# A change to a kernel

A Trainium2 kernel in raw Bass. Each change is traced through the code before it is run; then its result is given, and at the end why.

## The inputs

From the reference program:

~~~python
D_MODEL = 1024
BATCH = 1
SEQ = 256
DEPTH = 2
N_EVEN = (DEPTH + 1) // 2
N_ODD = DEPTH // 2
POOL_WINDOWS = (2, 4, 8, 16)
POOL_GROUPS = 4
POOL_WIDTH = D_MODEL // 2
POOL_GDIM = POOL_WIDTH // POOL_GROUPS
SGU_GROUPS = 4
SGU_WIDTH = D_MODEL // 2
SGU_GDIM = SGU_WIDTH // SGU_GROUPS
SGU_CHUNK = 128
EVEN_IN = POOL_WIDTH + 2 * SGU_WIDTH
EVEN_MIX = POOL_WIDTH + SGU_WIDTH
NSA_HEADS = 8
NSA_KV_GROUPS = 2
NSA_HPG = NSA_HEADS // NSA_KV_GROUPS
NSA_HEAD_DIM = 64
NSA_WIDTH = NSA_HEADS * NSA_HEAD_DIM
NSA_KV_WIDTH = NSA_KV_GROUPS * NSA_HEAD_DIM
CMP_BLOCK = 32
CMP_STRIDE = 16
CMP_HIDDEN = 128
SEL_BLOCK = 64
SEL_TOPK = 16
WINDOW = 512
Q_BLOCK = 128
FORCE_SCORE = 1.0e4
ROPE_THETA = 500000.0
ROPE_DIM = NSA_HEAD_DIM // 4
RET_HEADS = 4
RET_HEAD_DIM = 128
RET_WIDTH = RET_HEADS * RET_HEAD_DIM
RET_CHUNK = 128
RET_THETA = 10000.0
ODD_IN = NSA_WIDTH + 6 * NSA_KV_WIDTH + 3 * NSA_HEADS + 4 * RET_WIDTH
ODD_MIX = NSA_WIDTH + RET_WIDTH
NEG_INF = -1.0e30
N_MOD = 9
def setup_inputs(seed=0):
    out = dict(first_inputs(seed))
    for name, value in second_inputs(seed + 1).items():
        if name != "x":
            out[name + "_2"] = value
    return out
def setup_inputs(seed=0):
    import zlib
    import numpy as np
    out = dict(_drawn_inputs(seed))
    spreads = {}
    factors = {'ev_sgu_ln_g': 2.706,
     'ev_sgu_ln_b': 6.956,
     'od_cmp_k_pos': 8.0,
     'norm_g_2': 4.208,
     'da_subln_2': 8.0,
     'ga_q_norm_2': 8.0,
     'ga_k_norm_2': 8.0}
    for name, (base, spread) in spreads.items():
        noise = np.random.default_rng([zlib.crc32(name.encode()), seed]).standard_normal(out[name].shape)
        drawn = base * np.exp(spread * noise) if base else spread * noise
        out[name] = __import__('jax').numpy.asarray(drawn.astype(out[name].dtype))
    for name, factor in factors.items():
        out[name] = (out[name] * factor).astype(out[name].dtype)
    return out
~~~

## The kernel

This version passes the check below. Parts that the changes do not touch are left out, as marked.

~~~python
from collections import namedtuple
from contextlib import ExitStack
import numpy as np
import concourse.bass as bass
from concourse import mybir
P = 128
D = 1024
KD = D // P
T = 256
T2 = 2 * T
F = 2816
KF = F // P
# ... lines 13 to 15 left out
NADA = 9 * D // 256
NEG = -1.0e30
LAMBDA_INIT = 0.2
GU, DOWN = 2 * 11, 16
def SEG(blocks):
    return blocks, BLK, 2
# ... lines 22 to 29 stand in the diff
def plan():
    loads, done, ada = [0] * SLOTS, 0, 0
    starts = []
    for seg, (blocks, size, tiles) in enumerate(SEGMENTS):
        starts.append(len(SIZES))
        for b in range(blocks):
# ... lines 36 to 41 left out
            ORDER.append(("w", seg, n))
            if b == 1:
                for j in range(FILL.get(seg, 0)):
                    slot = (n + 1 + j % 2) % SLOTS
                    loads[slot] += 1
                    ORDER.append(("ada", ada, slot, loads[slot], len(ADA_SEG) + 1))
                    ADA_SEG[ada] = seg
                    ada += 1
        GEMV_AT[seg] = ada
        ada += GEMV.get(seg, 0)
    return starts
# ... lines 53 to 59 stand in the diff
def lin(table, n, i):
    return table[n] if isinstance(i, int) else i * (table[n + SLOTS] - table[n]) + table[n]
VEC_COLS = {}
_at = 0
for _name, _n in [("mix_pre", 16), ("mix_post", 16), ("ffn_pre", 16), ("ffn_post", 16), ("norm_g", 96),
                  ("pool_scale", 4), ("sgu_g", 4), ("sgu_b", 4), ("gn_g", 4), ("subln", 1), ("q_norm", 1),
                  ("k_norm", 1), ("ada_b", 144), ("c", 16), ("eps6", 1), ("eps5", 1), ("f_nsa", 1),
# ... lines 67 to 73 left out
for _name, _n in [("mask", 128), ("mask_c", 30), ("decay", 4 * 256), ("count", 64)]:
# ... lines 75 to 78 left out
def SEGS():
    n = {"L0": 4, "L1": 8, "L2": 14}.get(STOP)
    return SEGMENTS if n is None else SEGMENTS[:n] + [(2, SEGMENTS[n][1])]
Mark = namedtuple("Mark", "sem n")
def build(nc, A, out):
    fp32, f32r, i32 = mybir.dt.float32, mybir.dt.float32r, mybir.dt.int32
    ACT, ALU, AX = mybir.ActivationFunctionType, mybir.AluOpType, mybir.AxisListType.X
    MUL, ADD, SUB = ALU.mult, ALU.add, ALU.subtract
    ds = bass.ds
    with ExitStack() as ctx:
# ... lines 89 to 100 left out
        ACC = sb("acc", [P, T2])
        DIAG = sb("diag", [P, T2])
        VEC = sb("VEC", [P, NVEC])
        MOD = sb("MOD", [P, 144, 2])
# ... lines 105 to 110 left out
        BANK = [ctx.enter_context(nc.psum_tensor(f"bank{n}", [P, 512], fp32)) for n in range(8)]
# ... lines 112 to 119 left out
        def vec(name, a=0, n=None):
            at, size = VEC_COLS[name]
            return VEC[:, at + a:at + (size if n is None else a + n)]
# ... lines 123 to 140 left out
        def program(pe=None, act=None, dve=None, pool=None, sp=None):
            count = dict.fromkeys(names, 0)
            NV, NS, NT, NG = nc.vector, nc.scalar, nc.tensor, nc.gpsimd
            def up(name, n=1):
                count[name] += n
                return Mark(sems[name], count[name])
            def now(name):
                return Mark(sems[name], count[name])
            held_acc = [None]
            split = [0]
            def run(eng, blocks, unit, body, head=0):
                n, end = split[0], split[0] + blocks
                for _ in range(head):
                    body(0, n)
                    n += unit
                steps = (end - n - 2) // SLOTS
                if steps >= 2:
                    with eng.Fori(0, steps) as i:
                        for j in range(0, SLOTS, unit):
                            body(i, n + j)
                    n += SLOTS * steps
                while n < end:
                    body(0, n)
                    n += unit
            def load_weights():
                holds = [None] * SLOTS
                def load(slot, src, size, n_sem, n_count, dst_i=None):
                    if n_sem is not None:
                        sp.wait_ge(sems[n_sem], n_count)
                    sp.dma_start(RAW[slot][:, 0:size], src).then_inc(sems[f"w_in{slot}"], 16)
                stop = {"L0": 4, "L1": 8, "L2": 14}.get(STOP)
                n8 = nd = 0
                for seg, (blocks, size, tiles) in enumerate(SEGMENTS):
                    if stop is not None and seg > stop:
                        break
                    base = STARTS[seg]
                    src, at = (A["w_main"], n8) if size == BLK else (A["w_down"], nd)
                    if size == BLK:
                        n8 += blocks
                    else:
                        nd += blocks
                    def one(b):
                        slot = (base + b) % SLOTS
                        load(slot, src[at + b], size, *(holds[slot] or (None, 0)))
                        holds[slot] = ("tile_done", DONE[base + b])
                    for b in range(2):
                        one(b)
                    for x in ORDER:
                        if x[0] == "ada" and x[1] in FILLS[seg]:
                            slot = x[2]
                            load(slot, A["w_ada"][x[1]], BLK, *(holds[slot] or (None, 0)))
# ... lines 192 to 199 stand in the diff
                                sp.wait_ge(sems["ada_sum"], i * 32 * gemv + used)
                            src = A["w_ada"][ds(i * 2 * gemv + (GEMV_AT[seg] + gemv * t + h // 2), 1)].rearrange("a p n -> p (a n)")
                            sp.dma_start(HALVES[h % 2][:, :], src[:, h % 2 * (BLK // 2):(h % 2 + 1) * (BLK // 2)])\
# ... lines 203 to 212 stand in the diff
                            for j in range(SLOTS):
                                slot = (base + b + j) % SLOTS
                                sp.wait_ge(sems["tile_done"], lin(DONE, base + b + j - SLOTS, i))
                                sp.dma_start(RAW[slot][:, 0:size],
# ... lines 217 to 230 stand in the diff
                    act.wait_ge(sems[f"w_in{slot}"], lin(ARRIVED, n, i) * 16)
                    NS.activation(WHI[n % 2][:, 0:size], RAW[slot][:, 0:size], ACT.Copy).then_inc(sems["w_hi"], 1)
            def split_lo(i, n):
                if n < NBLK:
                    slot, size = n % SLOTS, SIZES[n]
# ... lines 236 to 274 left out
            def clear_sum(N):
                z = up("dve_step")
# ... lines 277 to 280 left out
            def add_square(i, s0, step, index, k, buf, N):
                first = isinstance(i, int) and not index
# ... lines 283 to 285 left out
                NV.tensor_tensor(YY[:, 0:N], YY[:, 0:N], SQ[buf][:, 0:N], ADD).then_inc(sems["sq_sum"], 1)
# ... lines 287 to 291 left out
                NV.tensor_tensor(GG[:, 0:N], GG[:, 0:N], DIAG[:, 0:N], ADD).then_inc(sems["gg_sum"], 1)
                dve.wait_ge(sems["hg"], i * step + (s0[1] + index + 1))
                NV.tensor_tensor(HG[:, 0:N], HG[:, 0:N], TMP[0][:, 0:N], ADD).then_inc(sems["hg_sum"], 1)
            def put_out(i, s0, step, index, dst, bank, buf, N, gains, k=None):
# ... lines 296 to 298 left out
                first = isinstance(i, int) and not index
# ... lines 300 to 312 left out
            def linear(blocks, N, dst, ready=(None,), gains=None, after=None, base=None):
                (n0, e0), s0 = base or here(), (count["sq"], count["sq_sum"], count["evac"])
                squares = gains is not None
                zero = clear_sum(N) if squares else None
                def at(i, n, per=2):
                    return 2 * (n - n0)
                if on(pe, None if ready[0] else after):
                    def body(i, n):
                        if n == n0 + 1 and isinstance(i, int) and ready[0] is not None:
                            return
                        pe.wait_ge(sems["w_lo"], lin(range(1, NBLK + 1), n, i))
                        banks = [BANK[2 * ((n - n0) % 2) + m] for m in range(2)]
                        if n - n0 >= 2:
                            pe.wait_ge(sems["evac"], i * 8 + (e0 + at(i, n) - 2))
                        if n == n0 and isinstance(i, int) and ready[0] is not None:
                            return first_blocks(N, n, ready, after)
                        for m in range(2):
                            three(banks[m], N, n, HN, m * P, KD, 2 * P).then_inc(sems["tile_done"], 1)
                    run(pe, blocks, 1, body, head=0 if base else 2)
                if on(act, now("gain") if squares and count["gain"] else None):
                    def body(i, n):
                        for m in range(2):
                            t = at(i, n) + m
                            act.wait_ge(sems["tile_done"], i * 8 + (DONE[n] - 1 + m))
                            put_out(i, s0, 8, t, dst[:, ds(i * 8 + t, 1), 0:N], BANK[2 * ((n - n0) % 2) + m], m, N, gains, t)
                        split_hi(i, n + 2)
                    run(act, blocks, 1, body, head=0 if base else 2)
                if on(dve, zero):
                    def body(i, n):
                        if squares:
                            for m in range(2):
                                add_square(i, s0, 8, at(i, n) + m, at(i, n) + m, m, N)
                        split_lo(i, n + 2)
                    run(dve, blocks, 1, body, head=0 if base else 2)
                split[0] += blocks
                for x in SUMS if squares else ():
                    up(x, 2 * blocks)
                return up("evac", 2 * blocks)
            def gemv_half(i, t, h, gemv, base):
                acc, dst = (t * gemv + h // 2) % 2, (ACC, DIAG)
                dve.wait_ge(sems[f"half_in{h % 2}"], i * 16 * 2 * gemv + 16 * (base + gemv * t + h // 2 + 1))
                if h % 2 == 0:
                    need = base + gemv * t + h // 2 - 1
                    if need > 0:
                        dve.wait_ge(sems["ada_red"], i * 2 * gemv + need)
                for k in range(4):
                    for s in range(2):
                        at = 16 * (base + gemv * t) + 8 * h + 2 * k + s
                        if at > 1:
                            dve.wait_ge(sems["ada_sum"], i * 32 * gemv + at - 1)
                        out, w, c = dst[acc][:, s * T:(s + 1) * T], HALVES[h % 2][:, k * T:(k + 1) * T], C[:, 4 * (h % 2) + k, s:s + 1]
                        if k == 0 and h % 2 == 0:
                            op = NV.tensor_scalar(out, w, c, None, MUL)
                        else:
                            op = NV.scalar_tensor_tensor(out, w, c, out, MUL, ADD)
                        op.then_inc(sems["ada_sum"], 1)
            def gemv_reduce(i, t, gemv, base):
                for a in range(gemv):
                    b = gemv * t + a
                    pe.wait_ge(sems["ada_sum"], i * 32 * gemv + 16 * (base + b + 1))
                    for m in range(2):
                        for s in range(2):
                            mm = NT.matmul(BANK[7][:, ds(i * 8 * gemv + (4 * b + 2 * m + s), 1)],
                                           (ACC, DIAG)[b % 2][:, s * T + m * P:s * T + (m + 1) * P], ones[:, 0:1],
                                           start=True, stop=True)
                    mm.then_inc(sems["ada_red"], 1)
            def adaln_gain(L, j, which, mods):
                at = (6 * L + 3 * which + j) * 2 * KD
                row, n = 3 * j + 1 + which, 2 * j + which
                mod = MOD[:, 72 * L + 8 * row:72 * L + 8 * row + 8, :]
                g = vec("norm_g", (6 * L + n) * KD, KD).unsqueeze(2).to_broadcast([P, KD, 2])
                done = up("gain")
                if on(dve, mods):
# ... lines 386 to 394 stand in the diff
                if planned and sp:
                    sp.wait_ge(*now("hn_hi"))
                    next(loader, None)
                if pe:
                    def body(i, n):
                        if n == n0:
# ... lines 401 to 416 stand in the diff
                            act.wait_ge(sems["tile_done"], i * 8 + (DONE[n] - 1 + m))
                            act.wait_ge(sems["g_lo"], i * 4 + (l0 + n - n0))
                            NS.activation(TMP[m][:, 0:N], BANK[m][:, 0:N], ACT.Silu).then_inc(sems["gate_read"], 1)
                        split_hi(i, n + 2)
                        act.wait_ge(sems["tile_done"], lin(DONE, n + 1, i))
                        split_hi(i, n + 3)
                        for m in range(2):
                            act.wait_ge(sems["up_done"], i * 4 + (u0 + n - n0 + m + 1))
                            NS.activation(G[0][:, ds(i * 4 + (n - n0 + m), 1), 0:N], TMP[m][:, 0:N], ACT.Copy)\
                                .then_inc(sems["g_hi"], 1)
# ... lines 427 to 438 stand in the diff
                            NV.tensor_tensor(TMP[m][:, 0:N], TMP[m][:, 0:N], BANK[2 + m][:, 0:N], MUL)\
                                .then_inc(sems["up_done"], 1)
                        split_lo(i, n + 3)
                        for m in range(2):
                            dve.wait_ge(sems["g_hi"], i * 4 + (h0 + n - n0 + m + 1))
# ... lines 444 to 467 stand in the diff
                    pe.wait_ge(*now("gate_read"))
                    pe.wait_ge(hidden.sem, hidden.n - 2)
                    def body(i, n):
                        m = (n - n1) // 2
                        if m >= 2 or not isinstance(i, int):
# ... lines 473 to 478 left out
                    run(pe, DOWN, 2, body, head=1)
                if on(act, hidden, now("gain") if count["gain"] else None):
                    NS.activation(SMALL[:, 47:48], vec("eps6"), ACT.Sqrt)
                    def body(i, n):
# ... lines 483 to 488 left out
                    run(act, DOWN, 2, body, head=1)
                if on(dve, zero):
                    def body(i, n):
# ... lines 492 to 495 left out
                    run(dve, DOWN, 2, body, head=1)
# ... lines 497 to 500 left out
            def on(eng, *marks):
                if eng is None:
                    return False
                for m in marks:
                    if m is not None:
                        eng.wait_ge(*m)
                return True
            def bcast(ap, *shape):
                return ap.to_broadcast([P, *shape])
            filling = {}
            def fill_begin(seg, bank, *free):
                filling.update(blocks=FILLS[seg], at=0, bank=BANK[bank], free=free)
            def fill(products):
                for _ in range(products):
                    block, tile, k = filling["at"] // 16, filling["at"] // 8, filling["at"] % 8
                    if block >= len(filling["blocks"]):
                        return
                    if pe:
                        slot, loads = ADA_AT[filling["blocks"][block]]
                        if filling["at"] == 0:
                            for m in (*filling["free"], silu_c):
                                if m is not None:
                                    pe.wait_ge(*m)
                        if filling["at"] % 16 == 0:
                            pe.wait_ge(sems[f"w_in{slot}"], 16 * loads)
                        col = k * 2 * P + (tile % 2) * P
                        mm = NT.matmul(filling["bank"][:, 2 * tile:2 * tile + 2], RAW[slot][:, col:col + P], C[:, k, :],
                                       start=k == 0, stop=k == KD - 1)
                        if filling["at"] % 16 == 15:
                            mm.then_inc(sems["ada_used"], 1)
                    filling["at"] += 1
            def fill_end():
# ... lines 533 to 537 left out
                tiles = slice(2 * filling["blocks"][0], 2 * filling["blocks"][0] + 2 * n)
                kept = up("ada_out")
                if on(dve, done):
                    NV.tensor_tensor(MOD[:, tiles, :], filling["bank"][:, 0:4 * n].rearrange("p (a s) -> p a s", s=2),
                                     vec("ada_b")[:, tiles].unsqueeze(2).to_broadcast([P, 2 * n, 2]), ADD).then_inc(kept.sem, 1)
                return kept
            def inverse_root(N, total, sums, at, *ready):
                c = N // P
                root, inv = up("root"), up("rstd")
                if on(act, total, *ready):
                    NS.activation(SMALL[:, at:at + c], sums, ACT.Sqrt, bias=vec("eps6"), scale=1.0 / D).then_inc(root.sem, 1)
# ... lines 549 to 568 left out
            def square_sum(c0, N, *ready):
# ... lines 570 to 584 left out
                total, kept = up("total", KD), up("dve_step")
                if on(dve, total):
                    NV.tensor_copy(SMALL[:, HH + c0 // P:HH + (c0 + N) // P], BANK[4][:, 0:N // P]).then_inc(kept.sem, 1)
                return kept
            def norms(N, post, n_pre, pre, ready, seg):
                fill_begin(seg, 7, *ready) if seg is not None else filling.update(blocks=[], at=0)
                if pe and count["ada_out"]:
                    pe.wait_ge(*now("ada_out"))
                if dve and count["gain"]:
                    dve.wait_ge(*now("gain"))
                known = ready[-1]
                if post:
# ... lines 597 to 605 left out
                    if pre:
# ... lines 607 to 609 left out
                        if on(dve, total):
# ... lines 611 to 613 left out
                            NV.scalar_tensor_tensor(hh, t1, 2.0, hh, MUL, ADD).then_inc(a3.sem, 1)
# ... lines 615 to 617 left out
                            NV.tensor_tensor(hh, hh, t2, ADD).then_inc(a5.sem, 1)
# ... lines 619 to 636 left out
                kept = fill_end()
                c0, r0, n0, h0, l0 = (count[x] for x in ("scaled", "resid", "normed", "hn_hi", "hn_lo"))
                if on(dve, *ready):
                    if post:
                        dve.wait_ge(*rs_y)
                    for j in range(KD + 4):
# ... lines 643 to 647 left out
                        if post and 0 <= k < KD:
                            dve.wait_ge(sems["scaled"], c0 + k + 1)
                            NV.tensor_tensor(H[:, k, 0:N], H[:, k, 0:N], TMP[k % 2][:, 0:N], ADD).then_inc(sems["resid"], 1)
# ... lines 651 to 660 left out
                        if k >= 0:
                            dve.wait_ge(sems["hn_hi"], h0 + k + 1)
# ... lines 663 to 669 left out
                if act:
                    for k in range(KD):
                        act.wait_ge(sems["normed"], n0 + k + 1)
# ... lines 673 to 677 left out
                        op.then_inc(sems["hn_hi"], 1)
# ... lines 679 to 683 left out
                return [[Mark(sems["hn_hi"], h0 + k + 1) for k in range(KD)],
                        [Mark(sems["hn_lo"], l0 + k + 1) for k in range(KD)], kept]
# ... lines 686 to 693 left out
            def rope(tiles, rot, cos, sin, *ready, banks=(4, 5, 6, 7)):
                free = [None] * len(banks)
                for j, t in enumerate(tiles):
                    b = j % len(banks)
                    bank = BANK[banks[b]]
                    turned = up("pe_step")
                    if on(pe, free[b], *ready):
                        NT.matmul(bank[:, 0:T], rot, t, start=True, stop=True).then_inc(turned.sem, 1)
                    part = up("dve_step")
                    if on(dve, turned):
                        NV.tensor_tensor(TMP[j % 2][:, 0:T], bank[:, 0:T], sin, MUL).then_inc(part.sem, 1)
                    free[b] = part
                    straight = up("dve_step")
                    if on(dve):
                        NV.tensor_tensor(t, t, cos, MUL).then_inc(straight.sem, 1)
                    done = up("dve_step")
                    if on(dve, straight):
                        NV.tensor_tensor(t, t, TMP[j % 2][:, 0:T], ADD).then_inc(done.sem, 1)
                return done
            def tile_norm(items, gain, factor, ready, eps=vec("eps6"), banks=(5, 6)):
# ... lines 714 to 734 left out
                def diagonal(j):
# ... lines 736 to 741 left out
                    if on(pe, diag, dones[b]):
                        NT.matmul(BANK[banks[b]][:, 0:N], ones, SQ[b][:, 0:N], start=True, stop=True).then_inc(spread.sem, 1)
                    spreads[b] = spread
                diagonal(0)
                for j in range(len(items) + 1):
                    if j + 1 < len(items):
                        diagonal(j + 1)
                    if j < len(items):
                        src, N, k = items[j]
                        done = up("dve_step")
                        if on(dve, spreads[j % 2]):
                            NV.scalar_tensor_tensor(src, src, gain(j), BANK[banks[j % 2]][:, 0:N], MUL, MUL).then_inc(done.sem, 1)
# ... lines 754 to 766 left out
            def by_token(src, dst, ready, free=None, banks=(4, 5)):
                last, marks = [free] * len(banks), []
                def step(g):
# ... lines 770 to 776 left out
                    kept = up("act_step")
                    if on(act, turned):
                        NS.activation(dst[:, j:j + n, :].rearrange("p a q -> p (a q)"), BANK[banks[b]][:, 0:n * P], ACT.Copy).then_inc(kept.sem, 1)
# ... lines 780 to 788 left out
            if act:
                act.dma_start(VEC[:, :], A["vec"]).then_inc(in_vec.sem, 16)
                act.dma_start(H[:, :, 0:T], A["x0"][:, :, 0:T]).then_inc(in_h.sem, 16)
                act.dma_start(H[:, :, T:T2], A["x0"][:, :, T:T2]).then_inc(in_ctx.sem, 16)
            loader = load_weights() if sp else None
# ... lines 794 to 797 left out
            if on(act, in_vec):
                NS.activation(SMALL[:, 48:64], vec("c"), ACT.Silu).then_inc(silu_c.sem, 1)
# ... lines 800 to 808 left out
            def pre(L, j, seqs=2):
                return [(T * s, T, lambda k, s=s: column(GA, ((L * 6 + j) * KD) * 2 + s, 2, k), lambda k, s=s: MOD[:, 72 * L + 24 * j + k, s:s + 1])
                        for s in range(seqs)]
            def post(L, j, seqs=2):
                return [(T * s, T, lambda k, s=s: column(GA, ((L * 6 + 3 + j) * KD) * 2 + s, 2, k), None) for s in range(seqs)]
            piece = carve()
            Z = piece(12, T)
# ... lines 816 to 819 left out
            VT = piece(8, P)
# ... lines 821 to 828 left out
            z = linear(6, T, Z, x, after=x[2])
# ... lines 830 to 832 left out
            if on(pool, in_tab):
                NG.affine_select(out=SGUW, in_=SGUW, compare_op=ALU.is_ge, fill=0.0, base=0,
# ... lines 835 to 839 left out
            for g in range(4):
                a = Z[:, g, :]
                src, w = a, 1
                for level in range(g + 1):
                    dst = (W1, W2)[level % 2]
                    s1, s2 = up("dve_step"), up("dve_step")
                    if on(dve, last):
                        NV.tensor_copy(dst[:, 0:w], src[:, 0:w]).then_inc(s1.sem, 1)
                        NV.tensor_tensor(dst[:, w:T], src[:, w:T], src[:, 0:T - w], ADD).then_inc(s2.sem, 1)
                    src, w, last = dst, 2 * w, s2
                d1, d2, d3 = up("dve_step"), up("dve_step"), up("dve_step")
                if on(dve, last):
                    NV.scalar_tensor_tensor(DIFF[:, g, w:T], src[:, w:T], 1.0 / w, a[:, w:T], MUL, SUB).then_inc(d1.sem, 1)
                    dve.wait_ge(*in_tab)
                    NV.tensor_tensor(DIFF[:, g, 0:w], src[:, 0:w], COUNT[:, g, 0:w], MUL).then_inc(d2.sem, 1)
# ... lines 855 to 861 stand in the diff
                scaled = up("act_step")
                if on(act, pooled):
                    NS.activation(DIFF[:, g, :], BANK[g][:, 0:T], ACT.Copy, scale=vec("pool_scale", g, 1)).then_inc(scaled.sem, 1)
                mixed = keep_split(DIFF[:, g, :], g, slice(0, T), scaled)
            V = Z[:, 8:12, :]
            def feature_sum(src, b, m0):
                s1, s2, s3, tot = up("dve_step"), up("dve_step"), up("dve_step"), up("pe_step")
                if on(dve, m0):
                    NV.tensor_tensor(W1, src[:, 0, :], src[:, 1, :], ADD).then_inc(s1.sem, 1)
                    NV.tensor_tensor(W2, src[:, 2, :], src[:, 3, :], ADD).then_inc(s2.sem, 1)
                    dve.wait_ge(*s2)
                    NV.tensor_tensor(W1, W1, W2, ADD).then_inc(s3.sem, 1)
# ... lines 874 to 876 left out
            fill(8)
            tot = feature_sum(V, 4, act_uv)
            fill(16)
# ... lines 880 to 882 left out
            cen = up("dve_step")
            if on(dve, mu):
                NV.tensor_tensor(V, V, DIAG[:, 0:T].unsqueeze(1).to_broadcast([P, 4, T]), SUB).then_inc(cen.sem, 1)
# ... lines 886 to 889 left out
            fill(24)
            root = up("act_step")
            if on(act, tot):
                NS.activation(DIAG[:, 0:T], BANK[5][:, 0:T], ACT.Sqrt, bias=vec("eps5"), scale=1.0 / 512).then_inc(root.sem, 1)
            inv = up("dve_step")
            if on(dve, root):
                NV.reciprocal(DIAG[:, 0:T], DIAG[:, 0:T]).then_inc(inv.sem, 1)
            nrm = up("dve_step")
            if on(dve, inv):
                NV.tensor_tensor(V, V, DIAG[:, 0:T].unsqueeze(1).to_broadcast([P, 4, T]), MUL).then_inc(nrm.sem, 1)
            aff = up("dve_step")
            if on(dve, nrm):
                for g in range(4):
                    op = NV.tensor_scalar(Z[:, 8 + g, :], Z[:, 8 + g, :], vec("sgu_g", g, 1), vec("sgu_b", g, 1), MUL, ADD)
                op.then_inc(aff.sem, 1)
            vt = all_by_token([Z[:, 8 + g, c * P:(c + 1) * P] for g in range(4) for c in range(2)], VT, aff)
            for g in range(4):
                mm_done = up("pe_step")
                if on(pe, vt, sguw, mixed):
# ... lines 909 to 912 left out
                if on(dve, mm_done):
                    NV.tensor_tensor(DIFF[:, g, :].rearrange("p (c t) -> p c t", c=2), BANK[g][:, 0:T].rearrange("p (c t) -> p c t", c=2),
                                     SGUB[:, g, :].unsqueeze(1).to_broadcast([P, 2, P]), ADD).then_inc(b1.sem, 1)
# ... lines 916 to 927 left out
            Z = piece(28, T)
# ... lines 929 to 935 left out
            COSN, SINN, COSR, SINR = (piece(T) for _ in range(4))
# ... lines 937 to 947 left out
            first = here()
            z1 = linear(5, T, Z, x, after=x[2])
# ... lines 950 to 953 left out
            for f, cos, sin in (("f_nsa", COSN, SINN), ("f_ret", COSR, SINR)):
                m = [up("dve_step") for _ in range(11)]
                if on(dve, posf):
# ... lines 957 to 961 left out
                    NV.tensor_scalar(ang, ACC[:, 0:T], vec(f), None, MUL).then_inc(m[0].sem, 1)
                    dve.wait_ge(*m[0])
                    NV.tensor_scalar(q, ang, 1.0 / (2 * np.pi), 12582912.0, MUL, ADD).then_inc(m[1].sem, 1)
                    dve.wait_ge(*m[1])
                    NV.tensor_scalar(q, q, -12582912.0, None, ADD).then_inc(m[2].sem, 1)
                    for j, c in enumerate((C1, C2, C3)):
                        dve.wait_ge(*m[2 + j])
                        NV.scalar_tensor_tensor(ang, q, -c, ang, MUL, ADD).then_inc(m[3 + j].sem, 1)
                    dve.wait_ge(*m[5])
                    NV.tensor_scalar(sin, ang, PI, -PI, ALU.min, ALU.max).then_inc(m[6].sem, 1)
                    NV.tensor_scalar(cos, ang, 0.5 * np.pi, None, ADD).then_inc(m[7].sem, 1)
# ... lines 973 to 975 left out
                    NV.tensor_tensor(cos, cos, q, ADD).then_inc(m[9].sem, 1)
# ... lines 977 to 988 left out
            ROT = (vec("rot_nsa"), COSN, SINN)
            roped = rope([Z[:, t, :] for t in (4, 6, 8)], *ROT, z1, vtok, banks=(5, 6, 7))
            z2 = linear(2, T, Z, base=first)
            roped = rope([Z[:, t, :] for t in range(4)], *ROT, z1, roped)
# ... lines 993 to 1018 left out
            ROT = (vec("rot_ret"), COSR, SINR)
            z3 = linear(1, T, Z, base=first)
            roped = rope([Z[:, t, :] for t in range(10, 14)], *ROT, z2, roped, ge)
            blk = blocks_of(1, hid)
            z4 = linear(2, T, Z, base=first)
            hid, ge = hidden_of(1, blk, roped)
            roped = rope([Z[:, t, :] for t in range(14, 18)], *ROT, z3, roped, ge)
# ... lines 1026 to 1045 left out
            if on(dve, th):
                NV.tensor_scalar(GT, GT, 0.5, 0.5, MUL, ADD).then_inc(sg.sem, 1)
# ... lines 1048 to 1062 left out
            for it in range(len(units) + 3):
# ... lines 1064 to 1072 left out
                if 0 <= w < len(units):
                    j, qt, hf, n, h64 = parts(w)
                    b, head = w % 3, j + 4 * hf
                    m1, m2, m3 = up("dve_step"), up("dve_step"), up("dve_step")
                    if on(dve, probs[w], gates):
                        NV.reciprocal(small(S_CO, w), small(S_SUM, w)).then_inc(m1.sem, 1)
                        dve.wait_ge(*m1)
                        NV.tensor_tensor(small(S_CO, w), small(S_CO, w), GT[:, qt, 3 * head:3 * head + 3], MUL).then_inc(m2.sem, 1)
# ... lines 1081 to 1086 left out
                if u < len(units):
# ... lines 1088 to 1090 left out
                    if on(dve, sc, trans.get(u - 3)):
                        NV.scalar_tensor_tensor(PC[b], BANK[2][:, 0:15], 0.125, MASKC[:, qt, :], MUL, ADD).then_inc(m1.sem, 1)
                        NV.scalar_tensor_tensor(PB[b][:, :, 0:n], BANK[u % 2][:, :].rearrange("p (a n) -> p a n", a=2)[:, :, 0:n], 0.125,
                                                MASK[:, 2 * P - n:2 * P].unsqueeze(1).to_broadcast([P, 2, n]), MUL, ADD).then_inc(m2.sem, 1)
# ... lines 1095 to 1169 left out
            for hh in range(2):
# ... lines 1171 to 1175 left out
                if on(dve, tot):
                    NV.scalar_tensor_tensor(o2, BANK[4 + hh][:, :], -1.0 / P, o2, MUL, ADD).then_inc(cen.sem, 1)
# ... lines 1178 to 1189 left out
            def attend(unit_list, scale, V, PB, PT, neg_lam, ready, fills=0):
                exps, mult, trans, copied, pv, kept = {}, {}, {}, {}, {}, {}
# ... lines 1192 to 1195 left out
                for it in range(last + 3):
# ... lines 1197 to 1233 left out
                    if 0 <= x1 < last:
# ... lines 1235 to 1237 left out
                        if on(act, exps[x1], trans.get(x1 - 3)):
# ... lines 1239 to 1242 left out
                    if 0 <= w < last:
# ... lines 1244 to 1246 left out
                        if on(pe, mult[w], copied.get(w - 2)):
# ... lines 1248 to 1250 left out
                        if on(act, tr, pv.get(w - 2)):
                            NS.activation(PT[b][:, 0:nk], BANK[4 + b][:, 0:nk], ACT.Copy).then_inc(cp.sem, 1)
                        trans[w], copied[w] = tr, cp
                    fill(fills)
                    if r >= 0:
# ... lines 1256 to 1258 left out
                        if on(pe, copied[r], kept.get(r - 1)):
# ... lines 1260 to 1265 left out
                        pv[r], kept[r] = o, ke
# ... lines 1267 to 1269 left out
            Z = piece(24, T2)
            VTK = piece(32, P)
            PB = [piece(2, T2) for _ in range(3)]
            PT = [piece(T2) for _ in range(2)]
            CS = piece(2, T)
            LAM = piece(4, 64)
            in_tab = up("in_tab", 32)
            if on(act, y):
                act.dma_start(CS, A["tab_da"]).then_inc(in_tab.sem, 16)
                act.dma_start(LAM, A["da_lambda"]).then_inc(in_tab.sem, 16)
# ... lines 1280 to 1302 stand in the diff
                NV.tensor_tensor(LAM[:, 0, :], LAM[:, 0, :], LAM[:, 1, :], MUL).then_inc(l1.sem, 1)
                NV.tensor_tensor(LAM[:, 2, :], LAM[:, 2, :], LAM[:, 3, :], MUL).then_inc(l2.sem, 1)
                dve.wait_ge(*l2)
                NV.tensor_reduce(LP[:, 0:1], LAM[:, 0, :], AX, ADD)
                NV.tensor_reduce(LP[:, 1:2], LAM[:, 2, :], AX, ADD).then_inc(l3.sem, 1)
# ... lines 1308 to 1310 left out
            l4, l5 = up("dve_step"), up("dve_step")
            if on(dve, le):
                NV.tensor_tensor(LP[:, 4:5], LP[:, 3:4], LP[:, 2:3], SUB).then_inc(l4.sem, 1)
                dve.wait_ge(*l4)
                NV.tensor_scalar(LP[:, 5:6], LP[:, 4:5], -LAMBDA_INIT, None, ADD).then_inc(l5.sem, 1)
            both = (slice(0, 64), slice(64, P))
            units = [(Z[:, h, :], Z[:, 8 + h, :], h, qt * P, 0 if qt < 2 else T, both, h) for h in range(8) for qt in range(4)]
            o = attend(units, 0.125, lambda c, h: VTK[:, 16 * (h // 4) + 4 * c + h % 4, :], PB, PT, LP[:, 5:6], [roped, vt, l5])
            x = tile_norm([(Y[:, h, :], T2, h) for h in range(8)], lambda h: vec("subln"), 1.0 - LAMBDA_INIT, [o])
            y = linear(4, T2, Y, x, post(0, 1))
# ... lines 1321 to 1323 left out
            if STOP == "L2":
                return finish(sp, [now("resid")])
            y = ffn(T2, post(1, 0), x, None, 14)
            piece = carve()
            Z = piece(12, T2)
            VTK = piece(8, P)
            PB = [piece(2, T2) for _ in range(3)]
            PT = [piece(T2) for _ in range(2)]
            CS = piece(2, T)
# ... lines 1333 to 1336 left out
            first = here()
            z1 = linear(2, T2, Z, x)
            linear(1, T, Z, base=first)
            vt = all_by_token([Z[:, 2 + g, c * P:(c + 1) * P] for c in range(4) for g in range(2)], VTK, z1)
            z = linear(3, T, Z, base=first)
            nqk = tile_norm([(Z[:, t, :], T2, None) for t in (0, 1)] + [(Z[:, t, 0:T], T, None) for t in range(4, 12)],
                            lambda j: vec("k_norm" if j < 2 else "q_norm"), None, [z, vt])
            if dve:
                dve.wait_ge(*in_tab)
            roped = rope([Z[:, t, 0:T] for t in (0, 1, *range(4, 12))], vec("rot_ax"), CS[:, 0, :], CS[:, 1, :], nqk)
# ... lines 1347 to 1357 left out
        def finish(sp, res):
            if sp:
                for m in res:
                    sp.wait_ge(*m)
                sp.dma_start(out, H[:, :, 0:T]).then_inc(sems["stored"], 16)
                sp.wait_ge(sems["stored"], 16)
# ... lines 1364 to 1404 left out
def tables():
# ... lines 1406 to 1416 left out
    count = np.stack([1.0 / np.minimum(np.arange(16) + 1, 2 ** (g + 1)) for g in range(4)]).reshape(1, 64)
# ... lines 1418 to 1422 left out
    return dict(mask=mask, mask_c=np.ascontiguousarray(mask_c), row_ok=row_ok, decay=decay,
                count=np.tile(count, (P, 1)).astype(f32), f_nsa=f_nsa[:, None], f_ret=np.tile(inv, 2)[:, None])
def kernel(**inputs):
    import concourse.bacc as bacc
    from concourse.bass_utils import run_bass_kernel_spmd
    I = {k: np.asarray(v) for k, v in inputs.items()}
# ... lines 1429 to 1446 left out
    parts = dict(
# ... lines 1448 to 1451 left out
        ada_b=by_feature(I["ada_b_2"]),
# ... lines 1453 to 1480 left out
~~~

## The check

Each version is built for the chip and then run in the instruction-level simulator with its race detector on. The run must end, and the outputs must be finite and agree with the reference within bounds. A version can fail by a data race, a semaphore race, a deadlock, NaN or inf, wrong values, a read of memory that it has not written, or a refusal by the build. The simulator fills memory that was never written with NaN and refuses most reads of bytes that still belong to an earlier tile.

## Change 1, to the kernel above

~~~diff
--- before.py
+++ after.py
@@ -22,8 +22,8 @@
 FFN = [SEG(GU), (DOWN, DBLK, 1)]
 SEGMENTS = ([SEG(6), SEG(4)] + FFN + [SEG(14), SEG(4)] + FFN + FFN + [SEG(12), SEG(4)] + FFN
             + FFN + [SEG(6), SEG(4)] + FFN)
-FILL = {0: 2, 1: 8}
-GEMV, PER_PAIR = {8: 22, 12: 20, 14: 20}, 2
+FILL = {0: 2, 1: 6}
+GEMV, PER_PAIR = {8: 20, 10: 4, 12: 20, 14: 20}, {8: 2, 10: 1, 12: 2, 14: 2}
 assert sum(FILL.values()) + sum(GEMV.values()) == 2 * NADA
 SLOTS = 4
 SIZES, DONE, ARRIVED, ORDER, ADA_SEG, GEMV_AT = [], [], [], [], {}, {}
@@ -53,7 +53,7 @@
 STARTS = plan()
 NBLK = len(SIZES)
 GEMVS = {seg: sum(n for k, n in GEMV.items() if k < seg) for seg in GEMV}
-GAINS_AFTER = {8: [(0, 0, 1), (0, 1, 0), (0, 1, 1), (0, 2, 0)], 12: [(0, 2, 1), (1, 0, 0)],
+GAINS_AFTER = {8: [(0, 0, 1), (0, 1, 0)], 10: [(0, 1, 1), (0, 2, 0)], 12: [(0, 2, 1), (1, 0, 0)],
                14: [(1, 0, 1), (1, 1, 0), (1, 1, 1), (1, 2, 0), (1, 2, 1)]}
 FILLS = {seg: [x[1] for x in ORDER if x[0] == "ada" and ADA_SEG[x[1]] == seg] for seg in range(len(SEGMENTS))}
 ADA_AT = {x[1]: (x[2], x[3]) for x in ORDER if x[0] == "ada"}
@@ -192,8 +192,10 @@
                             holds[slot] = ("ada_used", x[4])
                     if stop is not None and seg == stop:
                         break
-                    gemv, planned = PER_PAIR, GEMV.get(seg, 0)
+                    gemv, planned = PER_PAIR.get(seg, 0), GEMV.get(seg, 0)
                     def halves(i, t):
+                        if t < 0:
+                            return
                         for h in range(2 * gemv if t * gemv < planned else 0):
                             used = 8 * (2 * (GEMVS[seg] + gemv * t) + h - 1)
                             if used > 0:
@@ -203,10 +205,10 @@
                                 .then_inc(sems[f"half_in{h % 2}"], 16)
                     for b in range(2, 6 if blocks > 4 else 4):
                         one(b)
-                        if planned and b == 3:
+                        if planned and b == 5:
                             yield
                         if b % 2:
-                            halves(0, b // 2 - 1)
+                            halves(0, b // 2 - 2)
                     b, steps = 6, (blocks - 6) // SLOTS
                     if steps >= 2:
                         with sp.Fori(0, steps) as i:
@@ -217,14 +219,16 @@
                                              src[ds(i * SLOTS + (at + b + j), 1)].rearrange("a p n -> p (a n)"))\
                                     .then_inc(sems[f"w_in{slot}"], 16)
                                 if j % 2:
-                                    halves(i, (b + j) // 2 - 1)
+                                    halves(i, (b + j) // 2 - 2)
                         b += SLOTS * steps
                         for j in range(SLOTS):
                             holds[(base + b - SLOTS + j) % SLOTS] = ("tile_done", DONE[base + b - SLOTS + j])
                     while b < blocks:
                         one(b)
+                        if b % 2:
+                            halves(0, b // 2 - 2)
                         b += 1
-                    halves(0, blocks // 2 - 1)
+                    halves(0, blocks // 2 - 2)
             def split_hi(i, n):
                 if n < NBLK:
                     slot, size = n % SLOTS, SIZES[n]
@@ -386,9 +390,19 @@
                     NV.scalar_tensor_tensor(GA[:, at:at + 2 * KD].rearrange("p (k s) -> p k s", s=2), mod, (0.5, 1.0, 0.5)[j] if which else 1.0, g,
                                             MUL if which else ADD, MUL).then_inc(done.sem, 1)
                 return done
+            def gemv_keep(seg):
+                blocks, first = GEMV[seg], 2 * GEMV_AT[seg]
+                up("ada_sum", 16 * blocks)
+                reduced, kept = up("ada_red", blocks), up("ada_out")
+                if on(dve, reduced):
+                    NV.tensor_tensor(MOD[:, first:first + 2 * blocks, :], BANK[7][:, 0:4 * blocks].rearrange("p (a s) -> p a s", s=2),
+                                     vec("ada_b")[:, first:first + 2 * blocks].unsqueeze(2).to_broadcast([P, 2 * blocks, 2]), ADD)\
+                        .then_inc(kept.sem, 1)
+                for L, j, which in GAINS_AFTER[seg]:
+                    adaln_gain(L, j, which, kept)
             SUMS = ("sq", "sq_sum", "gg", "gg_sum", "hg", "hg_sum")
             def ffn(N, gains, ready, after=None, seg=None):
-                gemv, planned = PER_PAIR, GEMV.get(seg, 0)
+                gemv, planned = PER_PAIR.get(seg, 0), GEMV.get(seg, 0)
                 n0 = split[0]
                 g0, u0, h0, l0 = (count[x] for x in ("gate_read", "up_done", "g_hi", "g_lo"))
                 base = count["ada_red"]
@@ -401,16 +415,16 @@
                             pe.wait_ge(sems["w_lo"], n + 1)
                             return first_blocks(N, n, ready, after)
                         for s in range(2):
-                            if s == 0 and n > n0 and (n - n0 - 2) // 2 * gemv < planned:
-                                gemv_reduce(i, (n - n0) // 2 - 1, gemv, base)
+                            if s == 0 and n > n0 + 2 and planned:
+                                gemv_reduce(i, (n - n0) // 2 - 2, gemv, base)
                             pe.wait_ge(sems["w_lo"], lin(range(1, NBLK + 1), n + s, i))
                             if n > n0:
                                 pe.wait_ge(sems["up_done" if s else "gate_read"], i * 4 + ((u0 if s else g0) + n - n0))
                             for m in range(2):
                                 three(BANK[2 * s + m], N, n + s, HN, m * P, KD, 2 * P).then_inc(sems["tile_done"], 1)
-                    run(pe, GU, 2, body, head=1)
-                    if (GU // 2 - 1) * gemv < planned:
-                        gemv_reduce(0, GU // 2 - 1, gemv, base)
+                    run(pe, GU, 2, body, head=2)
+                    if planned:
+                        gemv_reduce(0, GU // 2 - 2, gemv, base)
                 if act:
                     def body(i, n):
                         for m in range(2):
@@ -427,12 +441,12 @@
                     run(act, GU, 2, body, head=1)
                 if dve:
                     def body(i, n):
-                        halves = 2 * gemv if (n - n0) // 2 * gemv < planned else 0
+                        halves = 2 * gemv if n > n0 else 0
                         for h in range(halves // 2):
-                            gemv_half(i, (n - n0) // 2, h, gemv, base)
+                            gemv_half(i, (n - n0) // 2 - 1, h, gemv, base)
                         split_lo(i, n + 2)
                         for h in range(halves // 2, halves):
-                            gemv_half(i, (n - n0) // 2, h, gemv, base)
+                            gemv_half(i, (n - n0) // 2 - 1, h, gemv, base)
                         for m in range(2):
                             dve.wait_ge(sems["gate_read"], i * 4 + (g0 + n - n0 + m + 1))
                             dve.wait_ge(sems["tile_done"], i * 8 + (DONE[n + 1] - 1 + m))
@@ -444,24 +458,15 @@
                             kt = ds(i * 4 + (n - n0 + m), 1)
                             NV.tensor_tensor(G[1][:, kt, 0:N], TMP[m][:, 0:N], G[0][:, kt, 0:N].bitcast(fp32), SUB)\
                                 .then_inc(sems["g_lo"], 1)
-                    run(dve, GU, 2, body, head=1)
+                    run(dve, GU, 2, body, head=2)
                 split[0] += GU
                 for x in ("gate_read", "up_done", "g_hi"):
                     up(x, KF)
                 hidden = up("g_lo", KF)
                 if planned:
-                    blocks = planned
-                    up("ada_sum", 16 * blocks)
-                    reduced, kept, halves_done = up("ada_red", blocks), up("ada_out"), now("ada_sum")
-                    first = 2 * GEMV_AT[seg]
-                    if on(dve, reduced):
-                        NV.tensor_tensor(MOD[:, first:first + 2 * blocks, :], BANK[7][:, 0:4 * blocks].rearrange("p (a s) -> p a s", s=2),
-                                         vec("ada_b")[:, first:first + 2 * blocks].unsqueeze(2).to_broadcast([P, 2 * blocks, 2]), ADD)\
-                            .then_inc(kept.sem, 1)
-                    for L, j, which in GAINS_AFTER[seg]:
-                        kept = adaln_gain(L, j, which, kept)
+                    gemv_keep(seg)
                     if act:
-                        act.wait_ge(*halves_done)
+                        act.wait_ge(*now("ada_sum"))
                 n1, e1, s0 = split[0], count["evac"], (count["sq"], count["sq_sum"], count["evac"])
                 zero = clear_sum(N)
                 if pe:
@@ -855,7 +860,7 @@
                     dve.wait_ge(*d2)
                     NV.tensor_tensor(DIFF[:, g, 0:w], DIFF[:, g, 0:w], a[:, 0:w], SUB).then_inc(d3.sem, 1)
                 last = d3
-                fill((0, 8, 12, 20)[g])
+                fill((4, 8, 10, 10)[g])
                 pooled = up("pe_step")
                 if on(pe, d3, in_tab):
                     NT.matmul(BANK[g][:, 0:T], POOLW[:, g, :], DIFF[:, g, :], start=True, stop=True).then_inc(pooled.sem, 1)
@@ -1280,23 +1285,42 @@
             x = norms(T2, post(0, 0), T2, pre(0, 1), [y], 10)
             first = here()
             ROT = (vec("rot_ax"), CS[:, 0, :], CS[:, 1, :])
+            ada0 = count["ada_red"]
+            if sp:
+                sp.wait_ge(*now("hn_hi"))
+                next(loader, None)
+            def ada_block(t):
+                if dve and t < 4:
+                    gemv_half(0, t, 0, 1, ada0)
+                    gemv_half(0, t, 1, 1, ada0)
+                if pe and t:
+                    gemv_reduce(0, t - 1, 1, ada0)
             z1 = linear(4, T2, Z, x, after=x[2])
             linear(1, T2, Z, base=first)
             if dve:
                 dve.wait_ge(*in_tab)
-            roped = rope([Z[:, t, 0:T] for t in range(4)], *ROT, z1)
+            roped = rope([Z[:, t, 0:T] for t in range(4)], *ROT, z1, banks=(4, 5, 6))
+            ada_block(0)
             z2 = linear(1, T2, Z, base=first)
-            roped = rope([Z[:, t, 0:T] for t in range(4, 8)], *ROT, z1, roped)
-            z3 = linear(2, T2, Z, base=first)
-            roped = rope([Z[:, t, 0:T] for t in range(8, 12)], *ROT, z2, roped)
+            roped = rope([Z[:, t, 0:T] for t in range(4, 8)], *ROT, z1, roped, banks=(4, 5, 6))
+            z3 = linear(1, T2, Z, base=first)
+            ada_block(1)
+            z3 = linear(1, T2, Z, base=first)
+            roped = rope([Z[:, t, 0:T] for t in range(8, 12)], *ROT, z2, roped, banks=(4, 5, 6))
             linear(1, T2, Z, base=first)
-            roped = rope([Z[:, t, 0:T] for t in range(12, 16)], *ROT, z3, roped)
-            z4 = linear(2, T2, Z, base=first)
+            ada_block(2)
+            z4 = linear(1, T2, Z, base=first)
+            roped = rope([Z[:, t, 0:T] for t in range(12, 16)], *ROT, z3, roped, banks=(4, 5, 6))
+            z4 = linear(1, T2, Z, base=first)
+            ada_block(3)
             z = linear(1, T2, Z, base=first)
+            ada_block(4)
+            gemv_keep(10)
+            roped = now("dve_step")
             vt = roped
             for f in range(2):
                 vt = all_by_token([Z[:, 16 + 4 * f + h, c * P:(c + 1) * P] for c in range(4) for h in range(4)],
-                                  VTK[:, 16 * f:16 * f + 16, :], (z4, z)[f], vt, (4, 5, 6, 7))
+                                  VTK[:, 16 * f:16 * f + 16, :], (z4, z)[f], vt, (4, 5, 6))
             l1, l2, l3 = up("dve_step"), up("dve_step"), up("dve_step")
             LP = SMALL[:, 16:24]
             if on(dve, in_tab, z):
~~~

### Trace

1. Hunks in order.
- Constants: FILL drops to 2+6, GEMV becomes {8:20, 10:4, 12:20, 14:20}, and PER_PAIR becomes a dict.
- GAINS_AFTER: two gains move from segment 8 to 10.
- Loader: `halves` shifts by one pair and skips t<0, the yield moves to b==5, and tail loads issue halves. This touches HALVES, `half_in*` and `ada_sum`.
- `gemv_keep`: new helper on BANK[7], MOD, `ada_red`, `ada_out` and `gain`.
- ffn: PE reduces two pairs late, DVE multiplies one pair late, and both use head=2.
- Pool loop: fill counts become 4, 8, 10, 10.
- Segment 10: `ada_block` is added, linears are split, and rope and by_token give up bank 7.

2. Totals. The sum is 8+64 = 72 = 2*NADA, since NADA=9*1024//256=36. The plan gives GEMV_AT 8, 28, 32, 52 for segments 8, 10, 12, 14, ending at 72. GEMVS is 0, 20, 24, 44.

3. Are gains computed before their MOD tiles exist? The fill covers 8 blocks, tiles 0..15, and (0,0,0) needs row 1, tiles 8..15. After segment 8, tiles reach 55: (0,0,1) needs 16..23, (0,1,0) needs 32..39, and the shift of `pre(0,1)` needs 24..31. After segment 10 they reach 63: (0,1,1) needs 40..47 and (0,2,0) needs 56..63. After 12 they reach 103: (0,2,1) needs 64..71 and (1,0,0) needs 80..87. `post(0, 1)` is first used by the linear after attend, past `gemv_keep(10)`. Every row is complete in time.

4. Loader, GU segment, 22 blocks, gemv=2. b=3 gives t=-1, which returns. b=5 gives t=0. The Fori has (22-6)//4=4 trips. j=1 gives 7//2-2=1 and j=3 gives 2, so i=3 reaches t=7 and 8. The final `halves(0, blocks // 2 - 2)` gives t=9. That is ten pairs, 20 blocks, each once.

5. Loader, segment 10, 12 blocks, gemv=1. b=5 gives t=0. Steps is 1, so the while loop runs: b=7, 9, 11 give t=1, 2, 3. The closing call has t=4, and 4<4 is false. Four blocks. Unplanned segments have gemv=0 and `0 < 0` false, so the range is empty.

6. ffn runs. With head=2, PE and DVE do n0, n0+2, then (22-4-2)//4=4 trips of two bodies, then n0+20: 11 pairs. Inside the loop PE reduces t=(4//2)-2=0 and 1, plus 2i. n0+20 reduces t=8, and the call after the run reduces t=9. DVE multiplies t=1, 2 plus 2i in the loop, t=0 at n0+2 and t=9 at n0+20. The largest looped split is n0+6+3+12=n0+21, still in the segment, so the linear tables hold. ACT keeps head=1; its counts are absolute, so differing loop shapes do not matter.

7. Can ffn deadlock? SP reaches halves t=0 after `one(5)`, which needs block 1 done. PE pair 0 does that with nothing from the halves. DVE pair 0 has split blocks 2 and 3. DVE pair 1 consumes t=0, and PE pair 2 opens by reducing it. DVE pair 2 waits for `ada_red` base+1 and base+2, which those reductions supply. SP loads blocks 6 and 7 before halves t=1, so `split_lo(n0+6)` in pair 2 has its data. At the tail, SP must finish t=9 before it loads the next segment's block 0. Halves 2 and 3 need only halves 0 and 1 consumed, and DVE does those before `split_lo(i, n + 2)`. The final PE reduction waits on DVE pair 10, whose tiles PE has already produced. No cycle.

8. Do the yields match? Segments 8, 10, 12, 14 yield once each; three ffns and the new `next(loader, None)` resume them. `one(4)` and `one(5)` now precede the hn_hi wait. They wait for tiles 0 and 1 of that segment, which need no later SP instruction.

9. Segment 10 semaphores. `ada0`=20. SP t=0 needs `ada_sum` 312 and 320, and segment 8 left 320. t=1 needs 328 and 336, which `ada_block(0)` gives. DVE block 0 waits `half_in` 16*21=336, and each half semaphore reaches 320 after segment 8 and 336 with that DMA. Block 2 reuses ACC and waits `ada_red` 21, given by PE in `ada_block(1)`. Block 3 waits 22, given in `ada_block(2)`. Accumulator parity starts even in segments 10 and 12 (bases 20, 24).

10. Segment 10 order. The linear for block 6 splits block 8, which SP loads after halves t=1; those need `ada_block(0)`, earlier on DVE. Block 8's linear splits 10, behind halves t=2, needing `ada_block(1)`, earlier. Block 10's linear splits segment 11's first block, behind halves t=3, needing `ada_block(2)`, earlier. This closes without a wait cycle.

11. Block coverage: 4+1+1+1+1+1+1+1+1=12. z2 covers tiles to 11 (rope 8..11). The second z3 ends with block 7, tiles to 15 (rope 12..15). The second z4 ends with block 10, tiles to 21 (first by_token uses 16..19). z covers 20..23.

12. BANK[7] in segment 10. Columns 0..15 are written by `start=True` products, each a complete group, so cleared has_written bits harm nothing. Linear holds banks 0..3, rope and by_token 4..6. Can later bank 7 writes meet the DVE read? `now("dve_step")` does not cover that read. However, `adaln_gain` makes DVE wait for `ada_out`, and l5, which attend takes as ready, follows it.

13. ACC and DIAG in segment 10. These linears have no gains, so no sums use them. t=0 writes ACC after rope, which follows z1 and the norms. Before any later clear, DVE waits `reduced`, so PE has finished reading. The carve needs 12288+4096+3072+1024+512+256=21248 columns. The HALVES and carve declarations are left out, so their aliasing cannot be checked. SP does keep the hn_hi wait, and DVE's last read is ordered before l5 through `reduced`.

14. Rope with three banks: `free[b]` becomes the read three tiles earlier, and the next call waits for the previous `roped`. By_token takes its bank list as a parameter; its step body is left out.

15. Fills: six blocks need 96 products. Printed calls fell from 88 against 128 to 80 against 96, so the shortfall shrank from 40 to 16. No printed line separates the g=0 call from g=1, so filling is already begun there. The unseen remainder covered 40 before.

16. `gemv_keep` in ffn raises the same counts as the removed code. ACT still waits for the final `ada_sum`. Gains now each wait for `ada_out` rather than for each other, and they write disjoint GA columns.

17. No fault was found. The riskiest new access is the half-block DMA into HALVES and the accumulation in ACC/DIAG during segment 10. It is closed by the `ada_sum` wait in `halves`, the `ada_red` wait in `gemv_half`, and `reduced` in `gemv_keep`. The remaining doubt is the undisclosed memory behind HALVES. The forecast is a pass.

Verdict before the run: it passes the check (chance of passing: 84 in 100).

### Result

The version passed the check.

## Why change 1 passed

A near version failed with a data race:

~~~text
RaceCondition: Single-core race (core 0)
WRITE(acc) without proper synchronization with prior op READ(acc) which is PE instruction #5327, but this WRITE is only synchronized with PE instructions through #5326.
Prior Instruction I-14563 :  PE Matmult out=[dt.float32@bank7_set:R[PE_tmp_14561][[512, 128], [1, 1]]] in=[dt.float32@VEC_set+473:[[985, 128], [1, 1]], dt.float32@acc_set:[[512, 128], [1, 128]]] start_tensor_calc=True stop_tensor_calc=True tile_size=(128, 128) tile_position=(0, 0) 
[cut]
~~~

From that version to this one:

~~~diff
--- before.py
+++ after.py
@@ -459,5 +459,5 @@
                             NV.tensor_tensor(G[1][:, kt, 0:N], TMP[m][:, 0:N], G[0][:, kt, 0:N].bitcast(fp32), SUB)\
                                 .then_inc(sems["g_lo"], 1)
-                    run(dve, GU, 2, body, head=1)
+                    run(dve, GU, 2, body, head=2)
                 split[0] += GU
                 for x in ("gate_read", "up_done", "g_hi"):
~~~

The weakest place is the wait in `gemv_half` that protects ACC and DIAG. Its guard `if need > 0:` is tested once, when the program is built, without the loop term. Segment 8 has base 0. Moving DVE to pair index minus one puts t=0 in pair 1. With `head=1` that pair is the first body of the Fori: need is -1 for h=0 and 0 for h=2, so neither wait is emitted on any trip, although the second trip, at t=2, needs `ada_red` 3 and 4. `run(dve, GU, 2, body, head=2)` peels t=0 out. The looped bodies then start at t=1, with need 1 and 2, and the waits carry `i * 2 * gemv`.

The near version differs only in that head. Its message names a write of acc against a PE matmul that reads acc into bank7 at a register offset, hence a looped `gemv_reduce`. DVE was ordered only through #5326, likely the last product of the preceding pair (`tile_done`); #5327 is likely the first matmul of the next reduction. The rule comes from the code and the message. Segments 12 and 14 start at bases 24 and 44, where the guard drops nothing.

The trace in hindsight. The forecast was right. Steps 6 and 7 carry it: DVE peels two pairs, and "DVE pair 2 waits for `ada_red` base+1 and base+2" is the protection in its first looped body; the near version keeps that wait, and loses the ones of DVE pairs 3, 5 and 7 (t=2, 4, 6) in segment 8. The trace never tested `if need > 0:` against base 0 inside a Fori, so it did not see why DVE's `head=2` is needed; step 17 ranked segment 10 riskiest, where bases start at 20 and the guard drops nothing. Step 8 is false in "They wait for tiles 0 and 1 of that segment": `one(4)` and `one(5)` wait for `DONE` of blocks 0 and 1, tiles 0 to 3; its conclusion stands. Steps 13, 14 and 15 rested partly on left-out lines. The pass settles, in the simulator only, the doubts over the memory behind HALVES and the fill remainder.

To carry over. When a software-pipelining shift moves a body's first use into a hardware loop, evaluate each build-time guard such as `need > 0` at the loop's first index with the smallest base: a wait it drops is dropped for every trip.
